# A change to a kernel

A Trainium2 kernel in Tile for eight cores. Each change is traced through the code before it is run; then its result is given, and at the end why.

## The inputs

From the reference program:

~~~python
D_MODEL = 1024
BATCH = 1
SEQ = 512
DEPTH = 2
DEC_BATCH = 1
DEC_SEQ = 512
PAST_LEN = 128
N_META = 16
GRID_W = 64
Q_BLOCK = 128
RMS_EPS = 1e-6
ROPE_THETA = 10000.0
MLA_HEADS = 4
MLA_Q_RANK = 384
MLA_KV_RANK = 256
MLA_NOPE = 128
MLA_ROPE = 64
MLA_V = 128
MLA_QK = MLA_NOPE + MLA_ROPE
CONV_DIM = D_MODEL // 2
CONV_WIDTH = 3
IN0_SPLITS = (MLA_Q_RANK, MLA_KV_RANK, MLA_ROPE, CONV_DIM, CONV_DIM, CONV_DIM)
IN0_DIM = MLA_Q_RANK + MLA_KV_RANK + MLA_ROPE + 3 * CONV_DIM
MIX0_DIM = MLA_HEADS * MLA_V + CONV_DIM
GQA_Q_HEADS = 8
GQA_KV_HEADS = 2
GQA_GROUP = GQA_Q_HEADS // GQA_KV_HEADS
GQA_HEAD_DIM = 128
AXIAL_DIM = GQA_HEAD_DIM // 2
IN1_DIM = (GQA_Q_HEADS + 2 * GQA_KV_HEADS) * GQA_HEAD_DIM
MIX1_DIM = GQA_Q_HEADS * GQA_HEAD_DIM
FFN_HIDDEN = ((8 * D_MODEL + 3 * 256 - 1) // (3 * 256)) * 256
N_EVEN = (DEPTH + 1) // 2
N_ODD = DEPTH // 2
kernel_name = 'hybrid_mla_conv_gqa_axial_encoder'
_drawn_inputs = setup_float32
def setup_float32(seed: int = 0) -> dict:
    key = jax.random.key(0)
    ks = jax.random.split(key, 22)
    def dense(k, shape, fan_in):
        return jax.random.normal(k, shape, jnp.float32) * fan_in ** -0.5
    def gain(k, shape):
        return 1.0 + 0.02 * jax.random.normal(k, shape, jnp.float32)
    return {
        'x_prompt': jax.random.normal(ks[0], (BATCH, SEQ, D_MODEL), jnp.float32),
        'x_sample': jax.random.normal(ks[1], (DEC_BATCH, DEC_SEQ, D_MODEL), jnp.float32),
        'meta_tokens': jax.random.normal(ks[2], (N_META, D_MODEL), jnp.float32),
        'mix_norm_g': gain(ks[3], (DEPTH, D_MODEL)),
        'ffn_norm_g': gain(ks[4], (DEPTH, D_MODEL)),
        'mla_w_in': dense(ks[5], (N_EVEN, D_MODEL, IN0_DIM), D_MODEL),
        'mla_q_a_g': gain(ks[6], (N_EVEN, MLA_Q_RANK)),
        'mla_kv_a_g': gain(ks[7], (N_EVEN, MLA_KV_RANK)),
        'mla_w_uq': dense(ks[8], (N_EVEN, MLA_Q_RANK, MLA_HEADS * MLA_QK), MLA_Q_RANK),
        'mla_w_ukv': dense(ks[9], (N_EVEN, MLA_KV_RANK, MLA_HEADS * (MLA_NOPE + MLA_V)), MLA_KV_RANK),
        'mla_q_g': gain(ks[10], (N_EVEN, MLA_QK)),
        'mla_k_g': gain(ks[11], (N_EVEN, MLA_QK)),
        'conv_w': dense(ks[12], (N_EVEN, CONV_WIDTH, CONV_DIM), CONV_WIDTH),
        'even_w_out': dense(ks[13], (N_EVEN, MIX0_DIM, D_MODEL), MIX0_DIM),
        'gqa_w_qkv': dense(ks[14], (N_ODD, D_MODEL, IN1_DIM), D_MODEL),
        'gqa_q_g': gain(ks[15], (N_ODD, GQA_HEAD_DIM)),
        'gqa_k_g': gain(ks[16], (N_ODD, GQA_HEAD_DIM)),
        'odd_w_out': dense(ks[17], (N_ODD, MIX1_DIM, D_MODEL), MIX1_DIM),
        'ffn_w1': dense(ks[18], (DEPTH, D_MODEL, FFN_HIDDEN), D_MODEL),
        'ffn_w3': dense(ks[19], (DEPTH, D_MODEL, FFN_HIDDEN), D_MODEL),
        'ffn_w2': dense(ks[20], (DEPTH, FFN_HIDDEN, D_MODEL), FFN_HIDDEN),
    }
def setup_float32(seed=0):
    import zlib
    import numpy as np
    out = dict(_drawn_inputs(seed))
    spreads = {}
    factors = {'ffn_norm_g': 3.177,
     'mla_q_a_g': 8.0,
     'mla_kv_a_g': 8.0,
     'mla_q_g': 8.0,
     'mla_k_g': 8.0,
     'gqa_q_g': 24.251,
     'gqa_k_g': 23.796}
    for name, (base, spread) in spreads.items():
        noise = np.random.default_rng([zlib.crc32(name.encode()), seed]).standard_normal(out[name].shape)
        drawn = base * np.exp(spread * noise) if base else spread * noise
        out[name] = jnp.asarray(drawn.astype(out[name].dtype))
    for name, factor in factors.items():
        out[name] = (out[name] * factor).astype(out[name].dtype)
    return out
def setup_inputs():
    return {k: jnp.asarray(v).astype(jnp.bfloat16) for k, v in setup_float32(0).items()}
~~~

## The kernel

This version passes the check below.

~~~python
import numpy as np
import ml_dtypes
from concourse import mybir, bass
from concourse.libnrt import PhysicalAddress, get_dma_mask_from_physical, logical_to_physical_core_id
BF = mybir.dt.bfloat16
F16 = mybir.dt.float16
F32 = mybir.dt.float32
ACT = mybir.ActivationFunctionType
ALU = mybir.AluOpType
AX = mybir.AxisListType
POOL = mybir.EngineType.Pool
EPS = 1e-6
SQ = 0.25
NW = 9
GROUP = [list(range(8))]
ALL = ("core_a", "core_b", "hbm")
def input_shard_spec():
    return {
        "x_prompt": (None, ALL, None),
        "x_sample": (None, ALL, None),
        "meta_tokens": (ALL, None),
        "ffn_w1": (None, None, "hbm"),
        "ffn_w3": (None, None, "hbm"),
        "ffn_w2": (None, "hbm", None),
    }
def _tables():
    def freqs(dim):
        return (np.float32(10000.0) ** (-np.arange(0, dim, 2, dtype=np.float32) / np.float32(dim))).astype(np.float32)
    f = freqs(64)
    p = np.arange(128)
    fr = f[p % 32]
    sign = np.where(p % 64 < 32, -1.0, 1.0).astype(np.float32)
    out = np.zeros((8, 128, 4, 66), np.float32)
    for c in range(8):
        pos = np.concatenate([16 + 64 * c + np.arange(64), 2 * c + np.arange(2)]).astype(np.float32)
        a0 = fr[:, None] * pos[None, :]
        row = np.concatenate([np.full(64, c), np.zeros(2)]).astype(np.float32)
        col = np.concatenate([np.arange(64), np.zeros(2)]).astype(np.float32)
        a1 = np.where(p[:, None] < 64, fr[:, None] * row[None, :], fr[:, None] * col[None, :]).astype(np.float32)
        out[c, :, 0] = np.cos(a0)
        out[c, :, 1] = np.sin(a0) * sign[:, None]
        out[c, :, 2] = np.cos(a1)
        out[c, :, 3] = np.sin(a1) * sign[:, None]
    return out.reshape(8, 128, 4 * 66)
def _consts():
    ident = np.eye(128, dtype=np.float32)
    perm = np.zeros((128, 128), np.float32)
    for i in range(128):
        perm[(i // 64) * 64 + (i % 64 + 32) % 64, i] = 1.0
    return np.concatenate([ident, perm], axis=1)
def pair_send(tc, cc, out_ap, in_ap, sem):
    n = 0
    for arm in tc.SwitchCoreId([POOL], n=128):
        ph = logical_to_physical_core_id(arm.logical ^ 1, 0, trn_type="TRN2")
        pa = PhysicalAddress.from_phys(ph)
        mask = get_dma_mask_from_physical(arm.pa.phys, ph)
        n = bin(mask).count("1")
        cc.remote_dma(out_ap, in_ap, remote_sem=sem, pid=pa.pnc, routing_id=pa.rid, dma_engine_mask=mask)
    return n
def root_send(tc, cc, out, in_ap, sem):
    n = 0
    for arm in tc.SwitchCoreId([POOL], n=128):
        r = arm.logical % 8
        ph = logical_to_physical_core_id(arm.logical - r, 0, trn_type="TRN2")
        pa = PhysicalAddress.from_phys(ph)
        mask = get_dma_mask_from_physical(arm.pa.phys, ph)
        if arm.logical < 8:
            n += bin(mask).count("1")
        cc.remote_dma(out[:, r, :], in_ap, remote_sem=sem, pid=pa.pnc, routing_id=pa.rid, dma_engine_mask=mask)
    return n
def kernel(tc, ins, outs):
    nc = tc.nc
    nc.scalar.preload_act_table_set("natural_log_exp_and_others")
    with (
        tc.sbuf_pool(name="one", bufs=1) as one,
        tc.sbuf_pool(name="wp", bufs=1) as wp,
        tc.sbuf_pool(name="tmp", bufs=2) as tmp,
        tc.psum_pool(name="ps", bufs=1) as ps,
    ):
        Kernel(tc, nc, ins, outs, one, wp, tmp, ps).run()
class Kernel:
    def __init__(self, tc, nc, ins, outs, one, wp, tmp, ps):
        self.tc, self.nc, self.ins, self.outs = tc, nc, ins, outs
        self.one, self.wp, self.tmp, self.ps = one, wp, tmp, ps
        self.wdma = []
        self.depth = 3
        self.flip = 0
    def T(self, name, shape, dt, tag=None, bufs=1):
        return self.one.tile(shape, dt, name=name, tag=tag or name, bufs=bufs)
    def B(self, shape, dt, name):
        return self.tmp.tile(shape, dt, name=name, tag="big", bufs=8)
    def S2(self, dt=F32):
        return self.ps.tile([128, 2, 512 if dt == F32 else 1024], dt, name="pS", tag="S", bufs=2)
    def M(self, dt=F32):
        return self.ps.tile([128, 512 if dt == F32 else 1024], dt, name="pM", tag="M", bufs=4)
    def paced(self, ins):
        self.wdma.append(ins)
        if len(self.wdma) > self.depth:
            self.tc.add_manual_dep(
                ins.ins, self.wdma[-1 - self.depth].ins.name,
                mybir.DependencyInfo(mybir.DependencyClass.Sync, mybir.DependencyReason.DATA), reason="pace",
            )
    def wload(self, name, src, k, width, tag="wc", parts=4):
        bufs = NW if tag == "wc" else 1
        t = self.wp.tile([128, k, width], BF, name=name, tag=tag, bufs=bufs)
        step = (k + parts - 1) // parts
        for a in range(0, k, step):
            b = min(k, a + step)
            self.paced(self.nc.sync.dma_start(out=t[:, a:b, :], in_=src[:, a:b, :]))
        return t
    def wcols(self, name, w2d, c0, c1, **kw):
        v = w2d.rearrange("(k p) n -> p k n", p=128)
        return self.wload(name, v[:, :, c0:c1], w2d.shape[0] // 128, c1 - c0, **kw)
    def load_ffn13(self, l):
        w1, w3 = self.ins["ffn_w1"][l], self.ins["ffn_w3"][l]
        self.w1, self.w3 = [], []
        for i, (a, b) in enumerate([(0, 512), (512, 1024), (1024, 1408)]):
            self.w1.append(self.wcols(f"w1_{l}_{i}", w1, a, b))
            self.w3.append(self.wcols(f"w3_{l}_{i}", w3, a, b))
    def load_ffn2(self, l):
        v = self.ins["ffn_w2"][l].rearrange("(k p) n -> p k n", p=128)
        self.w2 = [self.wload(f"w2_{l}_{i}", v[:, a:b, :], b - a, 1024) for i, (a, b) in enumerate([(0, 4), (4, 8), (8, 11)])]
    def rstd(self, out, ss, n, eps=EPS, mul=1.0):
        self.nc.scalar.activation(out, ss, ACT.Ln, bias=eps / mul ** 2, scale=1.0 / n / mul ** 2)
        self.nc.scalar.activation(out, out, ACT.Exp, scale=-0.5)
    def mm(self, out, lhsT, rhs, start, stop):
        self.nc.tensor.matmul(out, lhsT, rhs, start=bool(start), stop=bool(stop))
    def warm(self, n):
        p = self.M()
        for _ in range(n):
            self.mm(p[:], self.ones[:], self.fill[:], True, True)
    def run(self):
        nc, tc, ins = self.nc, self.tc, self.ins
        T, B, S2, M, mm = self.T, self.B, self.S2, self.M, self.mm
        V, A, G = nc.vector, nc.scalar, nc.gpsimd
        xs = [T(f"x{s}", [66, 1024], BF, f"al{s}") for s in range(2)]
        ident_b = T("identb", [128, 128], BF)
        c16 = T("c16", [128, 256], F16)
        cb = nc.inline_tensor(np.eye(128, dtype=np.float32).astype(ml_dtypes.bfloat16), name="cident")
        cf = nc.inline_tensor(_consts().astype(np.float16), name="cperm")
        ct = nc.inline_tensor(_tables(), name="ctab")
        rows0, rowsA, rowsB = T("rows0", [16, 128], BF), T("rowsA", [9, 128], BF), T("rowsB", [30, 128], BF)
        nc.sync.dma_start(out=xs[0][0:64, :], in_=ins["x_prompt"][0])
        nc.scalar.dma_start(out=ident_b[:], in_=cb[:, :])
        nc.sync.dma_start(out=xs[1][0:64, :], in_=ins["x_sample"][0])
        for s in range(2):
            nc.scalar.dma_start(out=xs[s][64:66, :], in_=ins["meta_tokens"][:, :])
        nc.gpsimd.dma_start(out=rows0[:], in_=ins["mix_norm_g"].rearrange("l (k p) -> (l k) p", p=128))
        win = ins["mla_w_in"][0]
        wlq = self.wcols("wlq", win, 0, 384, tag="wlq", parts=4)
        wlk = self.wcols("wlk", win, 384, 704, tag="wlk", parts=2)
        wuq = self.wload("wuq", ins["mla_w_uq"][0].rearrange("(k p) n -> p k n", p=128), 3, 768, tag="wuq", parts=1)
        wukv = self.wload("wukv", ins["mla_w_ukv"][0].rearrange("(k p) n -> p k n", p=128), 2, 1024, tag="wukv", parts=1)
        wconv = [self.wcols(f"wconv{i}", win, 704 + 512 * i, 1216 + 512 * i) for i in (1, 2, 0)]
        self.depth = 3
        wout0 = [self.wcols(f"wo0_{i}", ins["even_w_out"][0], 512 * i, 512 * i + 512) for i in range(2)]
        self.load_ffn13(0)
        self.load_ffn2(0)
        nc.gpsimd.dma_start(out=rowsA[0:3, :], in_=ins["mla_q_a_g"].rearrange("o (k p) -> (o k) p", p=128))
        nc.gpsimd.dma_start(out=rowsA[3:5, :], in_=ins["mla_kv_a_g"].rearrange("o (k p) -> (o k) p", p=128))
        for i, nm in enumerate(["mla_q_g", "mla_k_g"]):
            nc.gpsimd.dma_start(out=rowsA[5 + 2 * i:6 + 2 * i, :], in_=ins[nm][:, 0:128])
            for j in range(2):
                nc.gpsimd.dma_start(out=rowsA[6 + 2 * i:7 + 2 * i, 64 * j:64 * j + 64], in_=ins[nm][:, 128:192])
        nc.gpsimd.dma_start(out=c16[:], in_=cf[:, :])
        pid_g = nc.gpsimd.partition_id()
        tab = T("tab", [128, 4, 66], F32)
        nc.gpsimd.dma_start(out=tab[:].rearrange("p a b -> p (a b)"), in_=ct[bass.ds(pid_g, 1), :, :].rearrange("o p f -> (o p) f"))
        nc.gpsimd.dma_start(out=rowsB[0:16, :], in_=ins["ffn_norm_g"].rearrange("l (k p) -> (l k) p", p=128))
        nc.gpsimd.dma_start(out=rowsB[16:28, :], in_=ins["conv_w"].rearrange("o j (k p) -> (o j k) p", p=128))
        nc.gpsimd.dma_start(out=rowsB[28:29, :], in_=ins["gqa_q_g"][:, :])
        nc.gpsimd.dma_start(out=rowsB[29:30, :], in_=ins["gqa_k_g"][:, :])
        ones = self.ones = T("ones", [128, 128], BF)
        self.fill = T("fill", [128, 512], BF)
        V.memset(ones[:], 1.0)
        V.memset(self.fill[:], 0.0)
        omask = T("omask", [128, 2, 128], BF)
        V.memset(omask[:], 0.0)
        for i in range(2):
            V.memset(omask[64 * i:64 * i + 64, i, :], 1.0)
        eone = T("eone", [128, 128], BF)
        V.memset(eone[:], 1.5)
        self.ident = c16[:, 0:128]
        perm = c16[:, 128:256]
        self.pbuf = [T(f"pbuf{i}", [128, 640], F16) for i in range(3)]
        self.vk = T("vk", [128, 5, 128], F16)
        for t in self.pbuf:
            G.memset(t[:, 528:640], 0.0)
        G.memset(self.vk[:, 4, :], 0.0)
        sndA = T("sndA", [128, 3, 8, 66], F16, "snd1")
        sndB = T("sndB", [64, 2, 8, 66], F16, "snd2")
        rcvA = T("rcvA", [128, 3, 8, 66], F16)
        rcvB = T("rcvB", [128, 2, 8, 66], F16)
        G.memset(rcvB[64:128], 0.0)
        esnd = T("esnd", [128, 32], F32)
        ercv = T("ercv", [128, 8, 32], F32)
        orcv0 = T("orcv0", [128, 8, 66], F16)
        kvrcv = T("kvrcv", [128, 2, 8, 66], F16)
        qrcv = [T(f"qrcv{i}", [128, 8, 64], F16) for i in range(2)]
        orcv1 = [T(f"orcv1_{i}", [128, 8, 64], F16) for i in range(2)]
        hrcv = [T("hrcv0", [128, 8, 132], F16), T("hrcv1", [128, 8, 128], F16)]
        rrcv = [T("rrcv0", [128, 132], F32), T("rrcv1", [128, 128], F32)]
        prcv0 = [T(f"prcv0_{i}", [128, 4, 132], F16) for i in range(2)]
        cuts = [(0, 384), (384, 768), (768, 1024)]
        prcv1 = [T(f"prcv1_{i}", [128, b - a], F16) for i, (a, b) in enumerate(cuts)]
        frcv = [T(f"frcv{i}", [128, 8, b - a], BF) for i, (a, b) in enumerate(cuts)]
        shared = [rcvA, rcvB, ercv, orcv0, kvrcv, *qrcv, *orcv1, *hrcv, *rrcv, *prcv0, *prcv1, *frcv]
        def bc(ap, n):
            return ap.unsqueeze(1).to_broadcast([ap.shape[0], n, ap.shape[-1]])
        def cols(ap, n):
            return ap.rearrange("p (a c) -> p a c", c=n)
        hT = T("hT", [128, 8, 132], F32, "hres", 2)
        hTs = hT[:].rearrange("p k (s c) -> p k s c", s=2)
        with tc.collective(replica_groups=GROUP, shared_outs=[t[:] for t in shared], sems=24) as cc:
            sem = iter(cc.sems)
            def a2a(dst, src, pat):
                s = next(sem)
                i = cc.remote_dma_broadcast_einops(dst, src, remote_sem=s, rearrange=pat)
                return lambda: cc.wait_inc(s, i, acquire=[dst])
            wp = M()
            xp = [M(BF)[:].rearrange("p (k c) -> p k c", k=8) for s in range(2)]
            gp0 = M(BF)
            with tc.manual_schedule(engines={mybir.EngineType.PE}):
                for n in (6, 1, 2):
                    for _ in range(n):
                        mm(wp[:], ones[:], self.fill[:], True, True)
                    if n == 6 or n == 1:
                        s = 0 if n == 6 else 1
                        for k in range(8):
                            nc.tensor.transpose(xp[s][:, k, 0:66], xs[s][:, 128 * k:128 * k + 128], ident_b[0:66, 0:66])
                        if s == 0:
                            nc.tensor.transpose(gp0[:, 0:16], rows0[:], ident_b[0:16, 0:16])
            gt0 = T("gt0", [128, 16], F32)
            V.tensor_copy(gt0[:], gp0[:, 0:16])
            hi0 = T("hi0", [128, 8, 132], F16, "hn", 3)
            lo0 = T("lo0", [128, 8, 132], F16, "hn", 3)
            sq0 = B([128, 8, 132], BF, "sq0")
            hi0s, lo0s, sq0s = (t[:].rearrange("p k (s c) -> p k s c", s=2) for t in (hi0, lo0, sq0))
            g0b = gt0[:, 0:8].unsqueeze(2).to_broadcast([128, 8, 66])
            for s in range(2):
                V.tensor_tensor(hi0s[:, :, s, :], xp[s][:, :, 0:66], g0b, op=ALU.mult)
                A.activation(sq0s[:, :, s, :], xp[s][:, :, 0:66], ACT.Square)
            f = [B([128, 8, 66], F32, f"f0{s}") for s in range(2)]
            for s in range(2):
                V.tensor_tensor(f[s][:], xp[s][:, :, 0:66], g0b, op=ALU.mult)
                V.tensor_tensor(lo0s[:, :, s, :], f[s][:], hi0s[:, :, s, :], op=ALU.subtract)
                A.copy(hTs[:, :, s, :], xp[s][:, :, 0:66])
            def latent(dst, w, i, m, hx, j, last=2):
                for k in range(8):
                    mm(dst, w[:, k, 128 * i:128 * i + m], hx[:, k, :], i == 0 and j == 0 and k == 0, i == last and j == 1 and k == 7)
            lk, lq = M(), M()
            gA, gB = T("gA", [128, 9], F32), T("gB", [128, 30], F32)
            r0 = T("r0", [128, 132], F32)
            r02 = B([128, 132], F32, "r02")
            cqs = B([128, 3, 132], F32, "cqs")
            sqc = B([128, 3, 132], BF, "sqc")
            cks = B([128, 2, 132], F32, "cks")
            sqk = B([128, 2, 132], BF, "sqk")
            krt = B([64, 132], F32, "krt")
            wq_h = wuq[:].rearrange("p k (h e) -> p k h e", h=4)
            wkv_h = wukv[:].rearrange("p k (h e) -> p k h e", h=4)
            wqr = T("wqr", [128, 3, 4, 64], BF)
            G.tensor_copy(wqr[:], wq_h[:, :, :, 128:192])
            wqr2 = wqr[:].rearrange("p k h e -> p k (h e)")
            cu = T("cu", [128, 4, 2, 70], F16)
            gb = T("gb", [128, 4, 132], F32)
            gcs = T("gcs", [128, 4, 132], F32, "al1")
            krs = T("krs", [128, 132], F16)
            krg = T("krg", [128, 132], F16)
            for t in (krs, krg):
                G.memset(t[64:128, :], 0.0)
            G.memset(cu[:], 0.0)
            pair = lambda t: t[:].rearrange("p (b t) c -> p b (t c)", b=2)
            flat = lambda t, i: t[:, i].rearrange("p r c -> p (r c)")
            nb = lambda ap: ap.rearrange("p (a c) -> p a c", a=2)
            def split(src, nt, g0, name):
                gb = gA[:, g0:g0 + nt].unsqueeze(2).to_broadcast([128, nt, 132])
                hi, lo = T(f"lhi{name}", [128, nt, 132], F16), T(f"llo{name}", [128, nt, 132], F16)
                fg = B([128, nt, 132], F32, "fg")
                V.tensor_tensor(hi[:], src, gb, op=ALU.mult)
                V.tensor_tensor(fg[:], src, gb, op=ALU.mult)
                V.tensor_tensor(lo[:], fg[:], hi[:], op=ALU.subtract)
                return hi, lo
            def up(dst, w, parts, nk):
                n = 0
                for j in range(2):
                    for k in range(nk):
                        mm(dst, w(k), parts[j][:, k, :], n == 0, n == 2 * nk - 1)
                        n += 1
            def conv(part, z, t):
                for k in range(8):
                    mm(z[:, 132 * (t % 2):132 * (t % 2) + 132], wconv[part][:, k, 128 * t:128 * t + 128], hi0[:, k, :], k == 0, k == 7)
            E = mybir.EngineType
            with tc.manual_schedule(engines={E.PE, E.DVE, E.Activation}):
                for i in range(3):
                    latent(lq[:, 132 * i:132 * i + 132], wlq, i, 128, hi0, 0)
                ssx = M()
                for k in range(8):
                    mm(ssx[:, 0:132], ones[:], sq0[:, k, :], k == 0, k == 7)
                self.rstd(r0[:], ssx[:, 0:132], 1024)
                for i in range(3):
                    latent(lq[:, 132 * i:132 * i + 132], wlq, i, 128, lo0, 1)
                gpA = M(BF)
                nc.tensor.transpose(gpA[:, 0:9], rowsA[:], ident_b[0:9, 0:9])
                A.copy(gA[:], gpA[:, 0:9])
                V.tensor_tensor(cqs[:], cols(lq[:, 0:396], 132), bc(r0[:], 3), op=ALU.mult)
                A.activation(sqc[:], cqs[:], ACT.Square)
                qhl = split(cqs[:], 3, 0, "q")
                for j, hx in enumerate((hi0, lo0)):
                    for i in (0, 2, 1):
                        m = 128 if i < 2 else 64
                        latent(lk[0:m, 132 * i:132 * i + 132], wlk, i, m, hx, j, 1)
                V.tensor_tensor(cks[:], cols(lk[:, 0:264], 132), bc(r0[:], 2), op=ALU.mult)
                A.activation(sqk[:], cks[:], ACT.Square)
                V.tensor_tensor(krt[:], lk[0:64, 264:396], r0[0:64, :], op=ALU.mult)
                khl = split(cks[:], 2, 3, "k")
                for t in range(3):
                    mm(ssx[:, 132:264], ones[:], sqc[:, t, :], t == 0, t == 2)
                eq, ek = T("eq", [128, 132], BF), T("ek", [128, 132], BF)
                qrs, qrg = T("qrs", [128, 264], F16), T("qrg", [128, 264], F16)
                rk, sv, wk = (B([128, 132], F32, nm) for nm in ("rk", "sv", "wk"))
                rotk = T("rotk", [64, 132], F32)
                rot = T("rotq", [128, 264], F32, "al3")
                t2, t2k = B([128, 264], F32, "t2"), B([64, 132], F32, "t2k")
                sqn, sqkn = B([128, 2, 264], F16, "sqn"), B([128, 2, 264], F16, "sqkn")
                rq, rkn = B([128, 2, 264], F32, "rq"), B([128, 2, 264], F32, "rkn")
                gpB = M(BF)
                qn, kn = [M()], [M(), M()]
                qn.append(M())
                qp = S2()
                for pr in range(2):
                    up(qp[:, 0, 132 * pr:132 * pr + 132], lambda k: wqr2[:, k, 128 * pr:128 * pr + 128], qhl, 3)
                for t in range(2):
                    mm(ssx[:, 264:396], ones[:], sqk[:, t, :], t == 0, t == 1)
                def nope(raw, w, parts, nk, pr):
                    for h in (2 * pr, 2 * pr + 1):
                        up(raw[pr][:, 132 * (h % 2):132 * (h % 2) + 132], lambda k: w[:, k, h, 0:128], parts, nk)
                nope(qn, wq_h, qhl, 3, 0)
                nc.tensor.transpose(gpB[:, 0:30], rowsB[:], ident_b[0:30, 0:30])
                A.activation(qrg[:], qp[:, 0, 0:264], ACT.Copy, scale=gA[:, 6:7])
                A.activation(qrs[:], qp[:, 0, 0:264], ACT.Square, scale=SQ)
                A.activation(rk[:], ssx[:, 264:396], ACT.Ln, bias=EPS, scale=1.0 / 256)
                A.activation(wk[:], ssx[:, 264:396], ACT.Copy, bias=EPS * SQ * SQ, scale=SQ * SQ / 256)
                A.activation(eq[:], ssx[:, 132:264], ACT.Copy, scale=EPS / 384 * SQ * SQ, bias=0.0)
                A.activation(ek[:], ssx[:, 264:396], ACT.Copy, scale=EPS / 256 * SQ * SQ, bias=0.0)
                A.activation(sv[:], rk[:], ACT.Exp, scale=0.5)
                A.activation(rk[:], rk[:], ACT.Exp, scale=-0.5)
                G.tensor_scalar(krg[0:64, :], krt[:], gA[0:64, 8:9], None, op0=ALU.mult)
                kr2 = B([64, 132], F32, "kr2")
                G.tensor_tensor(kr2[:], krt[:], krt[:], op=ALU.mult)
                G.tensor_tensor(krs[0:64, :], kr2[:], wk[0:64, :], op=ALU.mult)
                mm(qp[:, 1, 264:396], perm, krg[:], True, False)
                mm(qp[:, 1, 0:264], perm, qrg[:], False, True)
                V.tensor_tensor(cols(t2k[:], 66), cols(qp[0:64, 1, 264:396], 66), bc(tab[0:64, 1, :], 2), op=ALU.mult)
                V.tensor_tensor(cols(t2[:], 66), cols(qp[:, 1, 0:264], 66), bc(tab[:, 1, :], 4), op=ALU.mult)
                G.tensor_tensor(cols(rotk[:], 66), cols(krg[0:64, :], 66), bc(tab[0:64, 0, :], 2), op=ALU.mult)
                G.tensor_tensor(rotk[:], rotk[:], t2k[:], op=ALU.add)
                G.tensor_tensor(rotk[:], rotk[:], sv[0:64, :], op=ALU.mult)
                G.tensor_tensor(cols(rot[:], 66), cols(qrg[:], 66), bc(tab[:, 0, :], 4), op=ALU.mult)
                V.tensor_tensor(rot[:], rot[:], t2[:], op=ALU.add)
                G.tensor_tensor(r02[:], r0[:], r0[:], op=ALU.mult)
                nope(kn, wkv_h, khl, 2, 0)
                nope(kn, wkv_h, khl, 2, 1)
                nope(qn, wq_h, qhl, 3, 1)
                A.activation(sqn[:, 0], qn[0][:, 0:264], ACT.Square, scale=SQ)
                A.copy(gB[:], gpB[:, 0:30])
                for pr in range(2):
                    A.activation(sqkn[:, pr], kn[pr][:, 0:264], ACT.Square, scale=SQ)
                A.activation(sqn[:, 1], qn[1][:, 0:264], ACT.Square, scale=SQ)
                ssk = S2()
                for pr in range(2):
                    for hh in range(2):
                        c = slice(132 * hh, 132 * hh + 132)
                        mm(ssk[:, pr, c], ones[:], sqkn[:, pr, c], True, False)
                        mm(ssk[:, pr, c], ones[:], krs[:], False, False)
                        mm(ssk[:, pr, c], eone[:], ek[:], False, True)
                self.rstd(rkn[:], ssk[:, :, 0:264], 192 * SQ * SQ, EPS * EPS)
                ssq = S2()
                for pr in range(2):
                    for hh in range(2):
                        c = slice(132 * hh, 132 * hh + 132)
                        mm(ssq[:, pr, c], ones[:], sqn[:, pr, c], True, False)
                        mm(ssq[:, pr, c], omask[:, hh, :], qrs[:, 132 * pr:132 * pr + 132], False, False)
                        mm(ssq[:, pr, c], eone[:], eq[:], False, True)
                self.rstd(rq[:], ssq[:, :, 0:264], 192 * SQ * SQ, EPS * EPS, 192 ** -0.5)
                vn = S2()
                for h in range(4):
                    up(vn[:, h // 2, 132 * (h % 2):132 * (h % 2) + 132], lambda k: wkv_h[:, k, h, 128:256], khl, 2)
                for pr in range(2):
                    c = slice(264 * pr, 264 * pr + 264)
                    V.scalar_tensor_tensor(flat(sndA, 1)[:, c], kn[pr][:, 0:264], gA[:, 7:8], rkn[:, pr, :], op0=ALU.mult, op1=ALU.mult)
                    G.tensor_tensor(cols(flat(sndB, 1)[:, c], 132), bc(rotk[:], 2), cols(rkn[0:64, pr, :], 132), op=ALU.mult)
                V.tensor_tensor(flat(sndA, 2).rearrange("p (b h c) -> p b h c", b=2, h=2), vn[:, :, 0:264].rearrange("p b (h c) -> p b h c", h=2),
                                rk[:].unsqueeze(1).unsqueeze(1).to_broadcast([128, 2, 2, 132]), op=ALU.mult)
                for pr in range(2):
                    c = slice(264 * pr, 264 * pr + 264)
                    V.scalar_tensor_tensor(flat(sndA, 0)[:, c], qn[pr][:, 0:264], gA[:, 5:6], rq[:, pr, :], op0=ALU.mult, op1=ALU.mult)
                sBq = sndB[:, 0].rearrange("p (pr hh s) c -> p pr hh (s c)", pr=2, hh=2)
                for hh in range(2):
                    q = slice(64 * hh, 64 * hh + 64)
                    (G, V)[hh].tensor_tensor(sBq[:, :, hh, :], nb(rot[q, :]), rq[q, :, 132 * hh:132 * hh + 132], op=ALU.mult)
                gw = T("gw", [128, 12], F32)
                V.tensor_copy(gw[:], gB[:, 16:28])
                wB = a2a(rcvB[0:64], sndB[:], "R p f S c -> S p f R c")
                wA = a2a(rcvA[:], sndA[:], "R p f S c -> S p f R c")
                z0 = S2()
                for t in range(4):
                    conv(0, z0[:, t // 2], t)
                V.tensor_tensor(gcs[:].rearrange("p (b t) c -> p b t c", b=2), z0[:, :, 0:264].rearrange("p b (t c) -> p b t c", t=2),
                                r02[:].unsqueeze(1).unsqueeze(1).to_broadcast([128, 2, 2, 132]), op=ALU.mult)
                z1 = [M(), M()]
                for b in range(2):
                    for t in (2 * b, 2 * b + 1):
                        conv(1, z1[b], t)
                    c4 = cu[:, 2 * b:2 * b + 2]
                    z4 = z1[b][:, 0:264].rearrange("p (t s c) -> p t s c", t=2, s=2)
                    g4 = gcs[:, 2 * b:2 * b + 2, :].rearrange("p t (s c) -> p t s c", s=2)
                    V.tensor_tensor(c4[:, :, :, 1:65], z4[:, :, :, 0:64], g4[:, :, :, 0:64], op=ALU.mult)
                    V.tensor_tensor(c4[:, :, :, 67:69], z4[:, :, :, 64:66], g4[:, :, :, 64:66], op=ALU.mult)
            dg01 = T("dg01", [128, 2, 4, 128], BF, "al0")
            dg = [dg01[:, 0], dg01[:, 1], T("dg2", [128, 4, 128], BF)]
            for j in range(3):
                G.tensor_tensor(dg[j][:], bc(self.ident, 4), gw[:, 4 * j:4 * j + 4].unsqueeze(2).to_broadcast([128, 4, 128]), op=ALU.mult)
            z2 = []
            def conv2(half):
                z2.append(M())
                for t in (2 * half, 2 * half + 1):
                    conv(2, z2[half], t)
            def gate(b):
                V.tensor_tensor(gb[:, 2 * b:2 * b + 2, :], cols(z2[b][:, 0:264], 132), bc(r0[:], 2), op=ALU.mult)
            conv2(0)
            gate(0)
            ev = esnd[:].rearrange("p (t s e) -> p t s e", t=4, s=2)
            for e, pos in enumerate((1, 64, 67, 68)):
                G.tensor_copy(ev[:, :, :, e], cu[:, :, :, pos])
            s3 = next(sem)
            i3 = cc.remote_dma_broadcast_einops(ercv[:], esnd[:], remote_sem=s3, repeat="R p f -> S p R f")
            wA()
            wB()
            yc = T("yc", [128, 4, 132], F16)
            def conv_tail():
                cc.wait_inc(s3, i3, acquire=[ercv[:]])
                evp = T("evp", [128, 10, 4, 2, 4], F32, "al2")
                G.memset(evp[:], 0.0)
                G.tensor_copy(evp[:, 1:9].rearrange("p r t s e -> p r (t s e)"), ercv[:])
                G.tensor_copy(evp[:, 0, :, :, 1], evp[:, 8, :, :, 3])
                G.tensor_copy(evp[:, 9, :, :, 2], evp[:, 1, :, :, 0])
                for (off, src), pos in zip(((0, 1), (2, 0), (0, 3), (2, 2)), (0, 65, 66, 69)):
                    G.tensor_copy(cu[:, :, :, pos], evp[:, bass.ds(pid_g + off, 1), :, :, src].rearrange("p o t s -> p (o t) s"))
            conv_tail()
            yp = []
            def conv_pe():
                for b in range(2):
                    yp.append(M())
                    for i in range(2):
                        t = 2 * b + i
                        for j in range(3):
                            mm(yp[b][:, 136 * i:136 * i + 136], dg[j][:, t, :], cu[:, t, :, j:j + 68], j == 0, j == 2)
            def conv_out():
                y4 = yc[:].rearrange("p t (s c) -> p t s c", s=2)
                g4 = gb[:].rearrange("p t (s c) -> p t s c", s=2)
                for b in range(2):
                    y = yp[b][:, 0:272].rearrange("p (t s c) -> p t s c", t=2, s=2)
                    t = slice(2 * b, 2 * b + 2)
                    V.tensor_tensor(y4[:, t, :, 0:64], y[:, :, :, 0:64], g4[:, t, :, 0:64], op=ALU.mult)
                    V.tensor_tensor(y4[:, t, :, 64:66], y[:, :, :, 66:68], g4[:, t, :, 64:66], op=ALU.mult)
            osnd0 = T("osnd0", [128, 528], F16, "osnd")
            fl = lambda t, i: t[:, i].rearrange("p r c -> p (r c)")
            wo = []
            def out0(last):
                if last:
                    wo.append(a2a(orcv0[:], osnd0[:].rearrange("p (s c) -> p s c", s=8), "R p S c -> S p R c"))
            self.attention("a0", [([fl(rcvA, 0)], fl(rcvA, 1)), ([fl(rcvB, 0)], fl(rcvB, 1))], fl(rcvA, 2), 528, osnd0, 5, lambda g: out0(True), {"fill": lambda: conv2(1), 0: lambda: gate(1), 2: conv_pe, 4: conv_out})
            h1 = T("h1", [128, 8, 132], F32, "hres", 2)
            hg = T("hg0", [128, 8, 132], F16, "hn", 3)
            sqh = B([128, 8, 132], BF, "sqh")
            pj = [M(), M(), M()]
            where = lambda o: pj[o // 3][:, 132 * (o % 3):132 * (o % 3) + 132]
            for k in range(4, 8):
                for o in range(8):
                    mm(where(o), wout0[o // 4][:, k, 128 * (o % 4):128 * (o % 4) + 128], yc[:, k - 4, :], k == 4 and o % 3 == 0, False)
            wo[0]()
            for o0, o1 in ((0, 3), (3, 6), (6, 8)):
                for o in range(o0, o1):
                    for h in range(4):
                        mm(where(o), wout0[o // 4][:, h, 128 * (o % 4):128 * (o % 4) + 128], fl2(orcv0, h), False, h == 3 and o == o1 - 1)
                pv = cols(pj[o0 // 3][:, 0:132 * (o1 - o0)], 132)
                self.land(h1, hT[:, o0:o1, :], pv, hg, sqh, gB[:, 0:8], o0, o1, 132)
            w2 = self.w2
            g = self.ffn_hidden(cc, sem, hg, sqh, hrcv[0], rrcv[0], 132)
            psnd = [T(f"psnd0_{i}", [128, 4, 132], F16, f"al{i + 2}") for i in range(2)]
            waits = []
            for half in range(2):
                for b in range(2):
                    p = M()
                    self.ffn_tiles(p, b, half, g["P"], w2)
                    A.copy(psnd[half][:, 2 * b:2 * b + 2, :], cols(p[:, 0:264], 132))
                s5 = next(sem)
                i5 = pair_send(tc, cc, prcv0[half][:], psnd[half][:], s5)
                waits.append((s5, i5, prcv0[half]))
            wqkv = [self.wcols(f"wqkv{i}", ins["gqa_w_qkv"][0], 512 * i, 512 * i + 512) for i in (2, 0, 1)]
            wout1 = [self.wcols(f"wo1_{i}", ins["odd_w_out"][0], 512 * i, 512 * i + 512) for i in range(2)]
            self.load_ffn13(1)
            self.load_ffn2(1)
            h1b = T("h1b", [128, 8, 132], F32, "hres", 2)
            hq = T("hg1", [128, 8, 132], F16, "hn", 3)
            sqb = B([128, 8, 132], BF, "sqb")
            for half in range(2):
                s5, i5, pr = waits[half]
                cc.wait_inc(s5, i5, acquire=[pr[:]])
                sl = slice(4 * half, 4 * half + 4)
                G.tensor_tensor(h1[:, sl, :], h1[:, sl, :], pr[:], op=ALU.add)
            for half in range(2):
                for b in range(2):
                    p = M()
                    self.ffn_tiles(p, b, half, g["O"], w2)
                    o0 = 4 * half + 2 * b
                    self.land(h1b, h1[:, o0:o0 + 2, :], cols(p[:, 0:264], 132), hq, sqb, gt0[:, 8:16], o0, o0 + 2, 132)
            kvsnd = T("kvsnd", [128, 2, 8, 66], F16, "snd1")
            qsnd2 = T("qsnd", [128, 2, 8, 64], F16, "snd2")
            qsnd = [qsnd2[:, a] for a in range(2)]
            hqs = hq[:].rearrange("p k (s c) -> p k s c", s=2)
            r1 = B([128, 132], F32, "r1")
            e1 = T("e1", [128, 132], BF)
            e1q = e1[:].rearrange("p (s c) -> p s c", s=2)
            q4 = [t.rearrange("p (v j s) c -> p v j (s c)", v=2, j=2) for t in qsnd]
            kv6 = kvsnd[:].rearrange("p f (v j s) c -> p f j v (s c)", v=2, j=2)
            def head_a(raw, n, cw, grow):
                gq = B([128, 512], F16, "hg1")
                A.activation(gq[:, 0:n], raw, ACT.Copy, scale=gB[:, grow:grow + 1])
                sq = B([128, 512], F16, "hs1")
                A.activation(sq[:, 0:n], raw, ACT.Square, scale=SQ)
                a = B([128, 512], F32, "ha1")
                G.tensor_tensor(cols(a[:, 0:n], cw), cols(gq[:, 0:n], cw), bc(tab[:, 2, 0:cw], n // cw), op=ALU.mult)
                return gq, sq, a
            def head_b(h, n, cw, mul, out, shape):
                gq, sq, a = h
                pp = S2()
                mm(pp[:, 0, 0:n], perm, gq[:, 0:n], True, True)
                mm(pp[:, 1, 0:n], ones[:], sq[:, 0:n], True, False)
                ne = n // (2 * cw)
                for i in range(ne):
                    mm(pp[:, 1, 2 * cw * i:2 * cw * (i + 1)], ones[:], e1q[:, :, 0:cw], False, i == ne - 1)
                r = B([128, 512], F32, "hr1")
                self.rstd(r[:, 0:n], pp[:, 1, 0:n], 128 * SQ * SQ, EPS * EPS, mul)
                b = B([128, 512], F32, "hb1")
                V.tensor_tensor(cols(b[:, 0:n], cw), cols(pp[:, 0, 0:n], cw), bc(tab[:, 3, 0:cw], n // cw), op=ALU.mult)
                V.tensor_tensor(a[:, 0:n], a[:, 0:n], b[:, 0:n], op=ALU.add)
                shp = lambda ap: ap.rearrange(shape[0], **shape[1])
                V.tensor_tensor(out, shp(a[:, 0:n]), shp(r[:, 0:n]), op=ALU.mult)
            E = mybir.EngineType
            with tc.manual_schedule(engines={E.PE, E.DVE, E.Activation}):
                kv = [M(), M()]
                for x in range(2):
                    for k in range(8):
                        for i in range(2):
                            mm(kv[x][:, 132 * i:132 * i + 132], wqkv[0][:, k, 256 * x + 128 * i:256 * x + 128 * i + 128], hq[:, k, :],
                               k == 0 and i == 0, k == 7 and i == 1)
                units = [(head_a(kv[0][:, 0:264], 264, 66, 29), 264, 66, 1.0, kv6[:, 0, 0], ("p (v x) -> p v x", dict(v=2)))]
                ssx = M()
                for k in range(8):
                    mm(ssx[:, 0:132], ones[:], sqb[:, k, :], k == 0, k == 7)
                A.activation(e1[:], ssx[:, 0:132], ACT.Copy, scale=EPS / 1024 * SQ * SQ, bias=0.0)
                self.rstd(r1[:], ssx[:, 0:132], 1024)
                for u in range(4):
                    a, v = u // 2, u % 2
                    raw = M()
                    for j in range(2):
                        for k in range(8):
                            c = 256 * j + 128 * a
                            mm(raw[:, 128 * j:128 * j + 128], wqkv[1 + v][:, k, c:c + 128], hqs[:, k, :, 0:64], k == 0, k == 7)
                    if u == 0:
                        V.tensor_tensor(kv6[:, 1, 0], cols(kv[1][:, 0:264], 132), bc(r1[:], 2), op=ALU.mult)
                        G.tensor_copy(kv6[:, 1, 1], kv6[:, 1, 0])
                    units.append((head_a(raw[:, 0:256], 256, 64, 28), 256, 64, 128 ** -0.5, q4[a][:, v], ("p (j x) -> p j x", dict(j=2))))
                    head_b(*units[u])
                    if u == 0:
                        G.tensor_copy(kv6[:, 0, 1], kv6[:, 0, 0])
                        wkv = a2a(kvrcv[:], kvsnd[:], "R p f S c -> S p f R c")
                    if u == 2:
                        wq = [a2a(qrcv[0][:], qsnd[0], "R p S c -> S p R c")]
                self.warm(3)
                head_b(*units[4])
                self.warm(8)
            wkv()
            wq[0]()
            wq.append(a2a(qrcv[1][:], qsnd[1], "R p S c -> S p R c"))
            wq[1]()
            osnd1 = T("osnd1", [128, 2, 512], F16, "osnd")
            wo = []
            def out1(gi):
                wo.append(a2a(orcv1[gi][:], osnd1[:, gi].rearrange("p (s c) -> p s c", s=8), "R p S c -> S p R c"))
            self.attention("a1", [([q[:].rearrange("p r c -> p (r c)") for q in qrcv], fl(kvrcv, 0))], fl(kvrcv, 1), 1024,
                           osnd1[:].rearrange("p a b -> p (a b)"), 4, out1, {})
            h2 = T("h2", [128, 8, 128], F32, "hres", 2)
            hf = T("hf", [128, 8, 128], F16, "hn", 3)
            sqf = B([128, 8, 128], BF, "sqf")
            h1v = h1b[:].rearrange("p k (s c) -> p k s c", s=2)
            pj = [M(), M(), M(), M()]
            for gi in range(2):
                wo[gi]()
                for o in range(8):
                    for vj in range(4):
                        h = 2 * vj + gi
                        mm(pj[o // 2][:, 128 * (o % 2):128 * (o % 2) + 128], wout1[o // 4][:, h, 128 * (o % 4):128 * (o % 4) + 128],
                           orcv1[gi][:, 2 * vj:2 * vj + 2, :].rearrange("p r c -> p (r c)"), gi == 0 and vj == 0 and o % 2 == 0, gi == 1 and vj == 3 and o % 2 == 1)
                    if gi == 1 and o % 2:
                        o0 = o - 1
                        pv = pj[o // 2][:, 0:256].rearrange("p (o s c) -> p o s c", o=2, s=2)
                        self.land(h2, h1v[:, o0:o + 1, :, 0:64], pv, hf, sqf, gB[:, 8:16], o0, o + 1, 128)
            hi = T("h2hi", [128, 8, 128], F16, "hn", 3)
            lo = T("h2lo", [128, 8, 128], F16, "hn", 3)
            G.tensor_copy(hi[:], h2[:])
            G.tensor_tensor(lo[:], h2[:], hi[:], op=ALU.subtract)
            g = self.ffn_hidden(cc, sem, hf, sqf, hrcv[1], rrcv[1], 128)
            def down(which, i):
                a, b = cuts[i]
                p = M()
                for j in range(11):
                    mm(p[:, 0:b - a], g[which][:, j, :], self.w2[j // 4][:, j % 4, a:b], j == 0, which == "P" and j == 10)
                if which == "P":
                    ps = T(f"psnd1_{i}", [128, b - a], F16)
                    A.copy(ps[:], p[:, 0:b - a])
                    s9 = next(sem)
                    i9 = pair_send(tc, cc, prcv1[i][:], ps[:], s9)
                    waits1[i] = (s9, i9)
                else:
                    n = (b - a) // 128
                    for k in range(n):
                        for m, part in enumerate((hi, lo)):
                            mm(p[:, 128 * k:128 * k + 128], part[:, a // 128 + k, :], self.ident, False, m == 1 and k == n - 1)
                    cc.wait_inc(*waits1[i], acquire=[prcv1[i][:]])
                    fs = T(f"fsnd{i}", [128, b - a], BF)
                    V.tensor_tensor(fs[:], p[:, 0:b - a], prcv1[i][:], op=ALU.add)
                    s10 = next(sem)
                    i10 = root_send(tc, cc, frcv[i], fs[:], s10)
                    stores.append((i, s10, i10))
            waits1, stores = {}, []
            for which, i in (("P", 0), ("P", 1), ("O", 0), ("O", 1), ("P", 2), ("O", 2)):
                down(which, i)
            pid_s = nc.partition_id(engines=[mybir.EngineType.SP, mybir.EngineType.Pool])
            with tc.If(pid_s == 0):
                for i, s10, i10 in stores:
                    a, b = cuts[i]
                    cc.wait_inc(s10, i10, acquire=[frcv[i][:]])
                    for s in range(2):
                        o = self.outs[s][0].rearrange("(r t) n -> t r n", r=8)
                        nc.sync.dma_start(out=o[:, :, a:b], in_=frcv[i][64 * s:64 * s + 64])
    def land(self, h, res, pv, hg, sq, gain, o0, o1, N):
        nc = self.nc
        hv = h[:, o0:o1, :]
        if len(pv.shape) == 4:
            nc.vector.tensor_tensor(hv.rearrange("p o (s c) -> p o s c", s=2), res, pv, op=ALU.add)
        else:
            nc.vector.tensor_tensor(hv, res, pv, op=ALU.add)
        nc.vector.tensor_tensor(hg[:, o0:o1, :], hv, gain[:, o0:o1].unsqueeze(2).to_broadcast([128, o1 - o0, N]), op=ALU.mult)
        nc.scalar.activation(sq[:, o0:o1, :], hv, ACT.Square)
    def ffn_hidden(self, cc, sem, hg, sq, hr, rr, N):
        nc, mm = self.nc, self.mm
        s1, s2 = next(sem), next(sem)
        i1 = pair_send(self.tc, cc, hr[:], hg[:], s1)
        groups = [(0, 3), (3, 6), (6, 9), (9, 11)] if N > 128 else [(0, 4), (4, 8), (8, 11)]
        gs = {who: self.T(f"g{who}_{N}", [128, 11, N], F16, f"g{who}") for who in "OP"}
        r = {"O": self.T(f"rO_{N}", [128, N], F32, "rO"), "P": rr}
        src = {"O": hg, "P": hr}
        for gi, (a, b) in enumerate(groups):
            for who in ("OP" if gi == 0 else "PO"):
                if gi == 0 and who == "P":
                    cc.wait_inc(s1, i1, acquire=[hr[:]])
                    cc.wait_inc(s2, i2, acquire=[rr[:]])
                p = [self.M(), self.M()]
                n = (b - a) * N
                first = gi == 0 and who == "O"
                for x, w in enumerate((self.w1, self.w3)):
                    idx = [(i, k) for k in range(8) for i in range(a, b)] if first and x == 0 else [(i, k) for i in range(a, b) for k in range(8)]
                    for i, k in idx:
                        mm(p[x][:, N * (i - a):N * (i - a) + N], w[i // 4][:, k, 128 * (i % 4):128 * (i % 4) + 128], src[who][:, k, :], k == 0 and (i == a or not (first and x == 0)), k == 7 and (i == b - 1 or not (first and x == 0)))
                    if first and x == 0:
                        ss = self.S2()
                        for k in range(8):
                            mm(ss[:, 0, 0:N], self.ones[:], sq[:, k, :], k == 0, k == 7)
                        self.rstd(r["O"][:], ss[:, 0, 0:N], 1024)
                        i2 = pair_send(self.tc, cc, rr[:], r["O"][:], s2)
                rb = r[who][:].unsqueeze(1).to_broadcast([128, b - a, N])
                v = lambda ap: ap.rearrange("p (a c) -> p a c", c=N)
                u, s, t = (self.B([128, 512], F32, nm) for nm in ("fu", "fs", "ft"))
                nc.vector.tensor_tensor(v(u[:, 0:n]), v(p[0][:, 0:n]), rb, op=ALU.mult)
                si = nc.scalar.activation(s[:, 0:n], u[:, 0:n], ACT.Silu)
                nc.vector.tensor_tensor(v(t[:, 0:n]), v(p[1][:, 0:n]), rb, op=ALU.mult)
                nc.vector.tensor_tensor(gs[who][:, a:b, :].rearrange("p a b -> p (a b)"), s[:, 0:n], t[:, 0:n], op=ALU.mult)
        pl = nc.scalar.preload_act_table_set("natural_log_exp_and_others")
        self.tc.add_manual_dep(pl.ins, si.ins.name, mybir.DependencyInfo(mybir.DependencyClass.NoSync, mybir.DependencyReason.DATA),
                               reason="table")
        return gs
    def ffn_tiles(self, p, b, half, g, w2):
        for i in range(2):
            c = 512 * half + 256 * b + 128 * i
            for j in range(11):
                self.mm(p[:, 132 * i:132 * i + 132], w2[j // 4][:, j % 4, c:c + 128], g[:, j, :], j == 0, j == 10)
    def attention(self, name, qk, vT, nq, osnd, per, done, hooks):
        nc, mm = self.nc, self.mm
        V, A = nc.vector, nc.scalar
        vk = self.vk
        nt = (nq + 127) // 128
        st, op = {}, {}
        width = lambda t: min(128, nq - 128 * t)
        def scores(t):
            n = width(t)
            S = self.S2()
            for j in range(2):
                for i, (q, k) in enumerate(qk):
                    mm(S[0:n, j, 0:264], q[t // 4 if len(q) > 1 else 0][:, 128 * (t % 4 if len(q) > 1 else t):][:, 0:n], k[:, 264 * j:264 * j + 264], i == 0, i == len(qk) - 1)
            st[t] = S
        def maxes(t):
            n = width(t)
            S = st[t]
            m = self.tmp.tile([128, 4], F32, name="st", tag="st", bufs=6)
            V.tensor_reduce(m[0:n, 1:2], S[0:n, :, 0:264], axis=AX.XY, op=ALU.max, negate=True)
            st[t] = (S, m)
        def exps(t):
            n = width(t)
            S, m = st[t]
            Pt = self.pbuf[t % 3]
            A.activation(Pt[0:n, 0:528].rearrange("p (a b) -> p a b", a=2), S[0:n, :, 0:264], ACT.Exp, bias=m[0:n, 1:2],
                         accum_out=m[0:n, 2:3])
            st[t] = (m, Pt)
        def norm(t):
            n = width(t)
            m, Pt = st[t]
            V.reciprocal(m[0:n, 3:4], m[0:n, 2:3])
            V.tensor_scalar(Pt[0:n, 0:528], Pt[0:n, 0:528], m[0:n, 3:4], None, op0=ALU.mult)
        def transp(t):
            n = width(t)
            m, Pt = st[t]
            tp = self.M(F16)
            for kt in range(5):
                nc.tensor.transpose(tp[:, 128 * kt:128 * kt + n], Pt[0:n, 128 * kt:128 * kt + 128], self.ident[0:n, 0:n])
            st[t] = tp
        def copy(t):
            n = width(t)
            tp = st[t][:].rearrange("p (k q) -> p k q", k=8)
            pT = self.B([128, 5, 128], F16, "pT")
            if t % 2 and nt == 8:
                V.tensor_copy(pT[:, :, 0:n], tp[:, 0:5, 0:n])
            else:
                A.copy(pT[:, :, 0:n], tp[:, 0:5, 0:n])
            st[t] = pT
        def values(t):
            n = width(t)
            pT = st.pop(t)
            b, o0 = t // 2, 128 * (t % 2)
            if b not in op:
                op[b] = self.M()
            for kt in range(5):
                mm(op[b][:, o0:o0 + n], vk[:, kt, :], pT[:, kt, 0:n], kt == 0, kt == 4)
            if t % 2 or t == nt - 1:
                A.copy(osnd[:, 256 * b:256 * b + o0 + n], op[b][:, 0:o0 + n])
            if t % per == per - 1 or t == nt - 1:
                done(t // per)
        E = mybir.EngineType
        with self.tc.manual_schedule(engines={E.PE, E.DVE, E.Activation}):
            scores(0)
            scores(1)
            maxes(0)
            exps(0)
            vp = self.M(F16)
            for t in range(5):
                n = 128 if t < 4 else 16
                nc.tensor.transpose(vp[0:n, 128 * t:128 * t + 128], vT[:, 128 * t:128 * t + n], self.ident)
            maxes(1)
            exps(1)
            V.tensor_copy(vk[:, 0:4, :], vp[:, 0:512].rearrange("p (k q) -> p k q", k=4))
            V.tensor_copy(vk[0:16, 4, :], vp[0:16, 512:640])
            if "fill" in hooks:
                hooks["fill"]()
            else:
                self.warm(4)
            for t in range(nt):
                norm(t)
                if t == 0:
                    transp(t)
                if t + 2 < nt:
                    scores(t + 2)
                if t:
                    transp(t)
                if f"p{t}" in hooks:
                    hooks[f"p{t}"]()
                copy(t)
                if t == 0 and 0 in hooks:
                    hooks[0]()
                if t + 2 < nt:
                    maxes(t + 2)
                    exps(t + 2)
                if t > 0:
                    values(t - 1)
                    if t in hooks:
                        hooks[t]()
            values(nt - 1)
def fl2(t, h):
    return t[:, 2 * h:2 * h + 2, :].rearrange("p r c -> p (r c)")
~~~

## The check

Each version is built for the chip and then run in the instruction-level simulator with its race detector on. The run must end, and the outputs must be finite and agree with the reference within bounds. A version can fail by a data race, a semaphore race, a deadlock, NaN or inf, wrong values, a read of memory that it has not written, or a refusal by the build. The simulator fills memory that was never written with NaN and refuses most reads of bytes that still belong to an earlier tile. Tile gives a tile its slot at its first write; tiles of one tag take their slots in the order in which the code first writes them, while other ready work may be reordered; a deadlock over slots is found when the kernel is built.

## Change 1, to the kernel above

~~~diff
--- before.py
+++ after.py
@@ -724,11 +724,13 @@
             A.activation(Pt[0:n, 0:528].rearrange("p (a b) -> p a b", a=2), S[0:n, :, 0:264], ACT.Exp, bias=m[0:n, 1:2],
                          accum_out=m[0:n, 2:3])
             st[t] = (m, Pt)
-        def norm(t):
+        def recip(t):
             n = width(t)
             m, Pt = st[t]
-            V.reciprocal(m[0:n, 3:4], m[0:n, 2:3])
-            V.tensor_scalar(Pt[0:n, 0:528], Pt[0:n, 0:528], m[0:n, 3:4], None, op0=ALU.mult)
+            r = self.tmp.tile([128, 1], F16, name="sr", tag="sr", bufs=4)
+            with nc.allow_low_precision(reason="one rounding of a softmax row's factor to fp16"):
+                V.reciprocal(r[0:n], m[0:n, 2:3])
+            rs[t] = r
         def transp(t):
             n = width(t)
             m, Pt = st[t]
@@ -740,7 +742,7 @@
             n = width(t)
             tp = st[t][:].rearrange("p (k q) -> p k q", k=8)
             pT = self.B([128, 5, 128], F16, "pT")
-            if t % 2 and nt == 8:
+            if t % 2:
                 V.tensor_copy(pT[:, :, 0:n], tp[:, 0:5, 0:n])
             else:
                 A.copy(pT[:, :, 0:n], tp[:, 0:5, 0:n])
@@ -750,13 +752,20 @@
             pT = st.pop(t)
             b, o0 = t // 2, 128 * (t % 2)
             if b not in op:
-                op[b] = self.M()
+                op[b] = (self.M(), self.M())
+            o, rb = op[b]
+            end = t % 2 or t == nt - 1
+            mm(rb[:, o0:o0 + n], rs[t][0:n].to_broadcast([n, 128]), self.ident[0:n, 0:n], True, True)
+            if end:
+                r = self.B([128, 256], F32, "rb")
+                A.copy(r[:, 0:o0 + n], rb[:, 0:o0 + n])
             for kt in range(5):
-                mm(op[b][:, o0:o0 + n], vk[:, kt, :], pT[:, kt, 0:n], kt == 0, kt == 4)
-            if t % 2 or t == nt - 1:
-                A.copy(osnd[:, 256 * b:256 * b + o0 + n], op[b][:, 0:o0 + n])
+                mm(o[:, o0:o0 + n], vk[:, kt, :], pT[:, kt, 0:n], kt == 0, kt == 4)
+            if end:
+                V.tensor_tensor(osnd[:, 256 * b:256 * b + o0 + n], o[:, 0:o0 + n], r[:, 0:o0 + n], op=ALU.mult)
             if t % per == per - 1 or t == nt - 1:
                 done(t // per)
+        rs = {}
         E = mybir.EngineType
         with self.tc.manual_schedule(engines={E.PE, E.DVE, E.Activation}):
             scores(0)
@@ -776,20 +785,15 @@
             else:
                 self.warm(4)
             for t in range(nt):
-                norm(t)
-                if t == 0:
-                    transp(t)
                 if t + 2 < nt:
                     scores(t + 2)
-                if t:
-                    transp(t)
-                if f"p{t}" in hooks:
-                    hooks[f"p{t}"]()
+                    maxes(t + 2)
+                recip(t)
+                transp(t)
                 copy(t)
                 if t == 0 and 0 in hooks:
                     hooks[0]()
                 if t + 2 < nt:
-                    maxes(t + 2)
                     exps(t + 2)
                 if t > 0:
                     values(t - 1)
~~~

### Trace

**1. The diff, hunk by hunk.**
- `norm` becomes `recip`. It no longer scales `Pt`. It writes an fp16 `[128, 1]` tile, new SBUF tag "sr", 4 slots, kept in `rs[t]`.
- `copy`: odd `t` now goes to VectorE in both attentions; formerly only when `nt == 8`.
- `values`: `op[b]` becomes a pair of PSUM tiles of tag "M" (`o`, `rb`). It adds a matmul of the broadcast `rs[t]` against the identity, an SBUF tile "rb" in tag "big" `[128, 256]` fp32, and a multiply into `osnd`.
- `rs = {}` is created before the loop.
- Loop order: `scores(t + 2)`, `maxes(t + 2)`, `recip(t)`, `transp(t)`, `copy(t)`, hook 0, `exps(t + 2)`, `values(t - 1)`, hook `t`. The `p{t}` hook is dropped.

**2. `recip` and its operand.** Who writes `m[0:n, 2:3]` first? `exps(t)` does, through `accum_out=m[0:n, 2:3]`. Trips 0 and 1 are covered by `exps(0)` and `exps(1)` ahead of the loop; trip t is covered by `exps(t)` issued on trip t-2. At that time `st[t]` is `(m, Pt)`, which `recip` unpacks, and `transp(t)` replaces it only afterwards. The row maximum is subtracted, so the sum is between about 1 and 528, and its reciprocal is a normal fp16 number. The fp16 output sits inside `nc.allow_low_precision`. It closes.

**3. The new matmul's operands.** `mm(rb[:, o0:o0 + n], rs[t][0:n].to_broadcast([n, 128]), self.ident[0:n, 0:n], True, True)`: the stationary operand is n partitions by 128 columns with step 0, and the moving one is n by n; both are fp16 in SBUF. The product at (p, q) is r[q] on all 128 partitions, which is the factor for query q, the column index of `o`. The Trainium skill gives fast weight load a column step range from -1,023 to 1,024, which contains 0. The output is fp32 in PSUM. For a0, t = 4, n = 16 and `o0` = 0, and `rs[4][0:16]` is written by `recip(4)`. Legal and written.

**4. Start flags within a bank.** In `rb`, t = 0 writes columns 0:128 and t = 1 writes 128:256, each a complete one-matmul group. The second `first_mm` clears the bank's bits but not its data, as the Trainium skill's PSUM page states, so the first half survives. In `o`, the first half's five-matmul group is finished before the second half's starts. The sums are right.

**5. The multiply into `osnd`.** `V.tensor_tensor(osnd[...], o[:, 0:o0 + n], r[:, 0:o0 + n], op=ALU.mult)` has one PSUM input and one SBUF input, so the limit of one PSUM tensor input on VectorE is kept. That is why `A.copy(r..., rb...)` exists. On odd t, `r` covers 256 columns, both halves written; at t = 4 of a0 it covers 16. `r` is created only under `end` and used only under `end`. It closes.

**6. The S slots and `pbuf`.** `scores(t + 2)` needs the slot of `S` for t, last read by `exps(t)`, issued a full iteration earlier or before the loop. `maxes(t + 2)` on VectorE waits only for those scores. `exps(t + 2)` writes `pbuf[(t + 2) % 3]`, last held by tile t-1, whose transposes were issued in trip t-1. No circular wait there.

**7. The M slots: does the second PSUM tile per pair fit?** Tag "M" has `bufs=4`; tag "S" has two slots of two banks. Those eight banks are all of PSUM. Tracing a0, where `nq` = 528 gives `nt` = 5 and hooks are `fill`, 0, 2 and 4:
- Before the loop: `vp`, read by the two VectorE copies into `vk`; then `conv2(1)` writes `z2[1]`.
- Trip 0: `transp(0)` writes `tp0`; `copy(0)` reads it; hook 0, `gate(1)`, reads `z2[1]` for the last time.
- Trip 1: `tp1`, read by `copy(1)`; `values(0)` writes `rb0` and `o0`, both staying live.
- Trip 2: `tp2`; `values(1)` completes `rb0` and `o0`, and their readers `A.copy` and `V.tensor_tensor` let them go. Hook 2, `conv_pe`, writes `yp[0]` and `yp[1]`.
- Trip 3: `tp3`, read by `copy(3)`; `values(2)` has b = 1, so it opens `rb1` and `o1`. Since `end` is false for t = 2 (`2 % 2` is 0 and `nt - 1` is 4), neither is read yet.
- Live at the end of trip 3: `yp[0]`, `yp[1]`, `rb1`, `o1`. That is four of four.
- Trip 4: `transp(4)` is the first write of `tp4`, a fifth tile.

**8. Can any of the four be released before `transp(4)`?**
- `rb1` is read by `A.copy(r[:, 0:o0 + n], rb[:, 0:o0 + n])` in `values(3)`. That copy needs the `rb` matmul of t = 3, which TensorE has behind `transp(4)`.
- `o1` is read by the multiply in `values(3)`, whose five matmuls are likewise behind `transp(4)`.
- `yp[0]` and `yp[1]` are read only in `conv_out`, hook 4, which runs after `values(3)` in the same trip. Its VectorE instructions stand behind the `osnd` multiply of `values(3)`, and that multiply waits for TensorE work behind `transp(4)`.

Could VectorE take `conv_out` earlier? The loop is under `manual_schedule(engines={E.PE, E.DVE, E.Activation})`, so these three engines keep the written order, and the Trainium skill describes VectorE's queue as strict FIFO. Could TensorE take the `values(3)` matmuls ahead of the transposes? The skill says only LDWEIGHTS is pulled ahead; matmuls stay in program order. So `transp(4)` waits for a slot whose every possible release waits for `transp(4)`.

**9. Does the count agree with the version that passed?** There `op[b]` is one tile. At its `transp(4)` the live set is `yp[0]`, `yp[1]`, `op[1]`, and `tp4` takes the fourth slot. The limit was met exactly, so one extra live tile exceeds it. The disagreement is therefore real and not a miscount.

**10. The second attention.** a1 has `nt` = 8 and empty hooks. Live at worst are `rb`, `o` and a `tp`: three, four with the next `tp` overlapping. This one has room; the fault belongs to a0 only.

**11. Remaining places.** "big" has 8 slots; each `rb` copy is consumed by VectorE in the same `values` call, and each `pT` by `values` one trip later, so no long-lived holders arise there. "sr" holds four: `rs[t]` is last read in `values(t)` in trip t+1, so two are live. The dropped `p{t}` hooks are passed by neither call to `attention`. No semaphore is added or removed, and `done(t // per)` still follows the last `osnd` write.

**12. Weighing.** Operands, arithmetic and lifetimes in SBUF hold up. The one fault is the PSUM slot cycle of steps 7 and 8 in the first attention at t = 4. It depends on no timing, and slots are settled at build time, so it should be met before any value is computed. The forecast is a deadlock over the "M" slots.

Verdict before the run: it deadlocks (chance of passing: 3 in 100).

### Result

The version deadlocked.

~~~text
concourse.bass_interp.DeadlockException: Deadlock detected!
Tile w2_0_1_192 (needed by I-193, InstDMACopy from kernel.py::109) is waiting for a slot of tag 'wc' of pool 'wp' (bufs=9); all of that tag's slots are held by w1_0_0_157, w1_0_1_167, w1_0_2_177, w2_0_0_187, w3_0_0_162, w3_0_1_172, w3_0_2_182, wo0_0_147, wo0_1_152.
Tile pM_895 (needed by I-896, InstMatmult from kernel.py::739) is waiting for a slot of tag 'M' of pool 'ps' (bufs=4); all of that tag's slots are held by pM_861, pM_868, pM_885, pM_886.
If the tiles on a line above must be live at the same time, raise bufs= for their tag or give some of them another tag.
Core 0, ins I-196, InstDMACopy from kernel.py::109 deadlocked waiting for instruction I-193, InstDMACopy from kernel.py::109 to complete in instruction I-196
Core 0, ins I-198, InstDMACopy from kernel.py::109 deadlocked waiting for instruction I-194, InstDMACopy from kernel.py::109 to complete in instruction I-198
Core 0, ins I-897, InstMatmult from kernel.py::739 deadlocked waiting for instruction I-896, InstMatmult from kernel.py::739 to start in instruction I-897
Core 0, ins I-898, InstMatmult from kernel.py::739 deadlocked waiting for instruction I-896, InstMatmult from kernel.py::739 to start in instruction I-898
Core 0, ins I-898, InstMatmult from kernel.py::739 deadlocked waiting for instruction I-897, InstMatmult from concourse/kernel
~~~

## Trying a fix

Steps 7 and 8 found it: `pM_895` is `tp4`, whose transpose is I-896; counted back through the code, `pM_861` and `pM_868` are the `yp` tiles and `pM_885`, `pM_886` the pair `op[1]`. A release must precede `transp(4)`; `conv_out` can move to hook 3.

~~~diff
--- before.py
+++ after.py
@@ -471,5 +471,5 @@
                 if last:
                     wo.append(a2a(orcv0[:], osnd0[:].rearrange("p (s c) -> p s c", s=8), "R p S c -> S p R c"))
-            self.attention("a0", [([fl(rcvA, 0)], fl(rcvA, 1)), ([fl(rcvB, 0)], fl(rcvB, 1))], fl(rcvA, 2), 528, osnd0, 5, lambda g: out0(True), {"fill": lambda: conv2(1), 0: lambda: gate(1), 2: conv_pe, 4: conv_out})
+            self.attention("a0", [([fl(rcvA, 0)], fl(rcvA, 1)), ([fl(rcvB, 0)], fl(rcvB, 1))], fl(rcvA, 2), 528, osnd0, 5, lambda g: out0(True), {"fill": lambda: conv2(1), 0: lambda: gate(1), 2: conv_pe, 3: conv_out})
             h1 = T("h1", [128, 8, 132], F32, "hres", 2)
             hg = T("hg0", [128, 8, 132], F16, "hn", 3)
~~~

In trip 3, `copy(3)` releases `tp3` before `values(2)` fills four slots; `conv_out` then reads both `yp` tiles, needing only `conv_pe` and gates already issued. `transp(4)` gets one slot. `values(4)` opens its pair after `values(3)` frees `op[1]`. No memory is added. The `wc` wait should go too, since its weights are used after the attention. The remaining risk is the unexecuted arithmetic: the fp16 factor and the step-0 operand. Chance of passing: 87 in 100.

The patched version passed the check.

The run confirms that moving `conv_out` to hook 3 ends the deadlock with the whole change kept, and that the arithmetic left open in the forecast passes; the patched version was not run on a chip. It cures the fault. It gives up some slack: `conv_out` comes one trip sooner after `conv_pe`, and `transp(4)` now waits for a `yp` tile to be read. It is not the only possible mend: `o` and `rb` each fill at most 256 of the 512 fp32 columns of their tiles, so one tile might hold both.

## Why change 1 failed

A tile's wait for a slot can end only if the remaining uses of some holder do not themselves wait for that tile's first write, whether through data or through the order kept on an engine. Here the limit is `bufs=4` of tag "M", and the order is that of `manual_schedule`. Before the change one `op` tile per pair kept the first attention within it: `yp` twice, `op[1]` and `tp` made exactly four.

On a chip. The build stops while the instructions are being ordered, so no program exists and nothing reaches a chip.

The trace in hindsight. The forecast was right, and by the true cause: steps 7 and 8 decided it, and step 9's recount of the old version, four of four, is correct.

The pass of the patched version bears out, for the check, what steps 2 to 5 conclude about the fp16 factor, the broadcast stationary operand, the start flags and the multiply. It also keeps two tiles per pair in the second attention, so its pass bears out step 10's finding that this attention has room.

To carry over. When a loop in fixed engine order keeps one more tile of a tag open across trips, count the tag's live tiles at every first write, including those a hook opens in one trip and reads in a later one. Where all slots are held, check that some holder's last use does not wait for that write, through data or through the order of an engine.
